# A change to a kernel

A Trainium2 kernel in Tile. Each change is traced through the code before it is run; then its result is given, and at the end why.

## The inputs

From the reference program:

~~~python
D_MODEL = 1024
BATCH = 1
SEQ = 512
DEPTH = 2
HEAD_DIM = 64
ATTN_Q_HEADS = D_MODEL // (2 * HEAD_DIM)
ATTN_KV_HEADS = max(1, ATTN_Q_HEADS // 4)
RET_HEADS = D_MODEL // (2 * HEAD_DIM)
ATTN_WIDTH = ATTN_Q_HEADS * HEAD_DIM
KV_WIDTH = ATTN_KV_HEADS * HEAD_DIM
RET_WIDTH = RET_HEADS * HEAD_DIM
MIX_WIDTH = ATTN_WIDTH + RET_WIDTH
IN_SPLITS = (ATTN_WIDTH,
             ATTN_WIDTH + KV_WIDTH,
             ATTN_WIDTH + 2 * KV_WIDTH,
             ATTN_WIDTH + 2 * KV_WIDTH + RET_WIDTH,
             ATTN_WIDTH + 2 * KV_WIDTH + 2 * RET_WIDTH,
             ATTN_WIDTH + 2 * KV_WIDTH + 3 * RET_WIDTH)
IN_WIDTH = ATTN_WIDTH + 2 * KV_WIDTH + 4 * RET_WIDTH
WINDOW = 128
ATTN_BLOCK = 128
RET_CHUNK = 128
ROPE_THETA = 10000.0
RET_THETA = 10000.0
D_FF = ((8 * D_MODEL // 3 + 127) // 128) * 128
LN_EPS = 1e-5
GN_EPS = 1e-6
DEEPNORM_ALPHA = (2 * DEPTH) ** 0.25
DEEPNORM_BETA = (8 * DEPTH) ** -0.25
DEPTH_2 = 1
N_META = 16
A_HEADS = 4
A_DK = 64
def setup_inputs(seed=0):
    out = dict(first_inputs(seed))
    for name, value in second_inputs(seed + 1).items():
        if name != "x":
            out[name + "_2"] = value
    return out
def setup_inputs(seed=0):
    import zlib
    import numpy as np
    out = dict(_drawn_inputs(seed))
    spreads = {}
    factors = {'attn_sinks': 8.0,
     'ffn1_norm_2': 4.47,
     'a_q_norm_2': 5.986,
     'a_k_norm_2': 6.563,
     'a_subln_2': 7.926,
     'b_kv_norm_2': 8.0,
     'b_q_norm_2': 8.0,
     'ffn2_norm_2': 8.0}
    for name, (base, spread) in spreads.items():
        noise = np.random.default_rng([zlib.crc32(name.encode()), seed]).standard_normal(out[name].shape)
        drawn = base * np.exp(spread * noise) if base else spread * noise
        out[name] = __import__('jax').numpy.asarray(drawn.astype(out[name].dtype))
    for name, factor in factors.items():
        out[name] = (out[name] * factor).astype(out[name].dtype)
    return out
~~~

## The kernel

This version passes the check below. Parts that the changes do not touch are left out, as marked.

~~~python
import math
from collections import deque
from contextlib import ExitStack
import numpy as np
import concourse.bass as bass
import concourse.tile as tile
from concourse import mybir
from concourse._compat import with_exitstack
F32 = mybir.dt.float32
F32R = mybir.dt.float32r
I32 = mybir.dt.int32
AF = mybir.ActivationFunctionType
OP = mybir.AluOpType
PSUM = bass.MemoryType.PSUM
ALPHA = 4.0 ** 0.25
NPT = 6
SIDE = 2
SP = 2
# ... lines 19 to 24 stand in the diff
def beside(c):
    if c == 1:
        return [[], [0, 1, 2, 3], [4, 5, 6, 7], []], 4
    if c == len(CHUNKS) - 1:
        return [[], [], [], [0, 1]], 2
    return [[2 * j, 2 * j + 1] for j in range(4)], 2
def stepped(c, j):
    return c > 1 or j > 0
NEG = -1.0e30
GROUPS = ("T", "V", "more", "K1", "ya", "ic")
TAKEN = -3.0e38
class Step:
    def __init__(self, part, heavy, run, after, ready, frees):
        self.part, self.heavy, self.run, self.after, self.ready, self.frees = part, heavy, run, after, ready, frees
        self.issued, self.end = False, 0.0
class Weights:
    RAW = 4
    def __init__(self, nc, pool, kinds, src, plan, scalar, lo_engines):
        self.nc, self.pool, self.src = nc, pool, src
        self.plan, self.scalar, self.lo_engines = plan, scalar, lo_engines
        self.parts, r = [], 0
        for k in kinds:
            if k == "S0":
                pair, r = (r, r + 1), r + 2
            if k == "W":
                self.parts.append((k, (r,)))
                r += 1
            else:
                self.parts.append((k, pair))
        self.n_raw = r
        self.raw, self.arrives, self.spent, self.user = {}, {}, set(), {}
        for i, (k, rs) in enumerate(self.parts):
            for x in rs:
                self.user[x] = i
        self.ready, self.pending, self.chain = {}, [], {}
        self.n_dma = self.n_prep = self.n_get = 0
        self.free = deque(("own", f"w{i}") for i in range(4))
        self.lent, self.used = set(), {}
        self.fence = self.scr = None
        self.scr_last = []
    def lend(self, group, *tiles):
        self.lent.add(group)
        for t in tiles:
            if isinstance(t, tuple):
                self.free.append((group, t))
# ... lines 70 to 86 left out
        w = self.pool.tile([128, 1024], F32, name="wraw", tag="wraw", bufs=self.RAW)
# ... lines 88 to 100 left out
    def _add(self, part, heavy, run, after=(), ready=0.0, frees=()):
# ... lines 102 to 104 left out
    def pump(self, n=1, force=False):
        for _ in range(n):
# ... lines 107 to 115 left out
            soon = self.plan.t["P"] + SB
# ... lines 117 to 128 left out
    def _begin(self, i, kind, rs, slot):
# ... lines 130 to 140 left out
        at = max(self.arrives[r] for r in rs)
        raw = [self.raw.get(r) for r in rs]
        ch = self.chain
        def split(src, n, after=(), frees=(), ready=0.0):
            h = self._add(i, False, lambda: self.scalar.activation(hi[:, :n], src, AF.Copy), after, ready)
            return self._add(i, True, lambda e: e.tensor_sub(lo[:, :n], src, hi[:, :n]), [h], 0.0, frees)
        if kind == "W":
            split(raw[0], 1024, (), rs, at)
        elif kind == "S0":
            ch["lo"] = split(raw[0], 1024, (), (), at)
        elif kind == "SA":
            a, b = raw
            scr = self.scr
            one = self._add(i, True, lambda e: e.tensor_sub(scr[:, 512:], a[:, :512], b[:, :512]), self.scr_last, at)
            two = self._add(i, True, lambda e: e.tensor_add(b[:, :512], b[:, :512], b[:, 512:]), [one], at)
# ... lines 156 to 166 left out
    def advance(self, upto=-1):
        t = self.plan.t
        more = True
        while more:
            more = False
            for s in self.pending:
# ... lines 173 to 176 left out
                if not must and ready > t["P"]:
# ... lines 178 to 180 left out
                if s.heavy:
                    on_v = max(t["V"], t["L"]) + 1.1 < max(t["G"], t["L"]) + 2.3
                    if not must and far and t["V" if on_v else "G"] > t["P"] + LB:
                        continue
                elif not must and far and t["S"] > t["P"] + SB:
# ... lines 186 to 215 left out
        slot, hi, lo = self.ready.pop(i)
# ... lines 217 to 226 left out
class Job:
    def __init__(self, steps=None, kind="light", ready=0.0, rank=1):
        self.steps, self.kind, self.ready, self.rank, self.cond = steps, kind, ready, rank, None
        self.end = {}
class Plan:
# ... lines 232 to 236 left out
        self.used, self.before, self.slots, self.psum = {}, {}, {}, set()
# ... lines 238 to 273 left out
    def op(self, e, us, writes, reads, shared=False):
        start = max(self.t[e], self.t["L"]) if shared else self.t[e]
        spans = []
        for ap, w in [(a, True) for a in writes] + [(a, False) for a in reads]:
# ... lines 278 to 284 left out
            for q0, q1, d0, d1, end, ew, ee in self.used.get(name, ()):
                if (w or ew) and q0 < p0 + pn and p0 < q1 and d0 < c1 and c0 < d1:
                    if ee != e:
                        start = max(start, end + self.LAG)
                    elif e != "P" and ew and not w:
# ... lines 290 to 300 left out
class Room:
    owner = {}
    def __init__(self, plan, pool, words, name, n):
        self.plan, self.pool, self.words, self.name = plan, pool, words, name
# ... lines 305 to 315 left out
    def take(self, shape, dtype):
        now = self.plan.t["P"]
# ... lines 318 to 335 left out
    def __init__(self, plan, pool, psum=False):
        self.plan, self.pool, self.psum = plan, pool, psum
# ... lines 338 to 343 left out
class Engine:
    def __init__(self, plan, key, engine):
        self.plan, self.key, self.engine = plan, key, engine
    def __getattr__(self, name):
        f = getattr(self.engine, name)
        def call(*args, **kw):
# ... lines 350 to 360 left out
            for a in writes[-1:] if self.key == "P" else writes + reads:
# ... lines 362 to 365 left out
            if self.key == "P":
# ... lines 367 to 375 left out
def build(ctx, tc, t, out, stop=None, dbg=None):
    nc = tc.nc
    ctx.enter_context(tc.manual_schedule())
    plan = Plan()
    V, S, G, PE = (Engine(plan, k, e) for k, e in zip("VSGP", (nc.vector, nc.scalar, nc.gpsimd, nc.tensor)))
    const = Pool(plan, ctx.enter_context(tc.tile_pool(name="const", bufs=1)))
    main = Pool(plan, ctx.enter_context(tc.tile_pool(name="main", bufs=1)))
    wpool = Pool(plan, ctx.enter_context(tc.tile_pool(name="weights", bufs=1)))
    ps = Pool(plan, ctx.enter_context(tc.tile_pool(name="ps", bufs=1, space=PSUM)), True)
    accs, ss, ms = Room(plan, ps, 512, "acc", 4), Room(plan, ps, 512, "s", 2), Room(plan, ps, 512, "m", 2)
    tmps, smalls = Room(plan, main, 528, "tmp", 7), Room(plan, main, 16, "small", 9)
    def want(room, *shapes, spare=0):
        n = len(shapes)
        while True:
            if room.count() < n + spare:
                yield lambda: room.count() >= n + spare
                continue
            at = room.when(n)
            if at <= plan.t["P"] + 0.2:
                break
            yield at
        r = [room.take(u, F32) for u in shapes]
        return r[0] if n == 1 else r
    def have(room, shape=(128, 512), dtype=F32):
        while True:
            until(lambda: room.count() > 0)
            at, now = room.when(1), plan.t["P"]
            if at <= now + 0.2:
                break
            if not run_due():
                idle(min([at] + [due(j) for j in eligible() if due(j) > now]))
        return room.take(shape, dtype)
# ... lines 408 to 415 left out
    B, C = Ctx(), Ctx()
    B.x, B.h = ("xh", "xl"), ("Qa", "Qb")
    C.zo = 16
    def newx(tags):
        return [main.tile([128, 8, 528], F32R, name="x", tag=g) for g in tags]
    X = newx(B.x)
# ... lines 422 to 445 left out
    def split_x(k, half):
        yield there[k, half]
        c = slice(256 * half, 256 * half + 256)
        z = Z[:, k, 16 + c.start:16 + c.stop]
        S.activation(X[0][:, k, c], z, AF.Copy)
        yield
        either(256).tensor_sub(X[1][:, k, c], z, X[0][:, k, c])
    def load_rest():
# ... lines 454 to 457 left out
        nc.gpsimd.dma_start(Z[:, :, 0:16], t["meta"])
# ... lines 459 to 464 left out
    B.jobs, B.lanes, B.side, B.norm = [], 2, 1, {}
    def spawn(steps, kind="light", rank=1):
        job = Job(steps, kind, max(plan.cur.end.values(), default=0.0) + plan.LAG, rank)
        B.jobs.append(job)
        return job
    def eligible():
        pick = []
        for kind, lanes in (("light", 99), ("heavy", B.lanes), ("side", B.side), ("slow", 1)):
            pick += sorted((j for j in B.jobs if j.kind == kind), key=lambda j: j.rank)[:lanes]
        return [j for j in pick if j.cond is None or j.cond()]
    def step(job):
        job.cond, job.end = None, {}
        last, plan.cur = plan.cur, job
        k = next(job.steps, False)
        plan.cur = last
        if k is False:
            B.jobs.remove(job)
# ... lines 482 to 489 left out
    def due(j):
        at = j.ready
        if j.kind == "slow":
            at = max(at, plan.t["V"] - SLOW)
        if j.rank > 1:
            at = max(at, plan.t["V"] - BACK, plan.t["S"] - BACK)
        return at
    def run_due():
        ran = False
        while True:
            for j in eligible():
                if due(j) <= plan.t["P"]:
# ... lines 502 to 510 left out
    def idle(upto):
        n = int((upto - plan.t["P"]) * WARM / 0.118)
        rooms = [r for r in (ms, ss, accs) if r.open and r._at(r.open[0]) <= plan.t["P"]]
# ... lines 514 to 519 left out
        plan.t["P"] = max(plan.t["P"], upto)
    def until(done):
        while not done():
            W.advance()
            W.pump()
            if not run_due() and not done():
                idle(min(due(j) for j in eligible()))
    def drain():
        until(lambda: not B.jobs)
# ... lines 529 to 542 left out
    class Norm:
        def __init__(self, kind, halves, g=None, b=None, rms=None, xo=0):
            self.kind, self.halves, self.g, self.b, self.rms, self.xo = kind, halves, g, b, rms, xo
            self.zo = C.zo
# ... lines 547 to 552 left out
        def less(self, m):
            if self.kind == "rms" or self.c is None:
                return False
            self.full.add(m)
            until(lambda: self.shift not in B.jobs)
            return True
        def _acc(self, m, h):
# ... lines 560 to 562 left out
            if self.kind != "rms" and m not in self.full:
                yield lambda: self.shift not in B.jobs
                either(n).tensor_sub(z, z, self.c[:, c0:c1])
                yield
            if self.kind == "both":
                q = yield from want(tmps, (128, n))
# ... lines 569 to 585 left out
            q = self.s2[:, c0:c1] if first else (yield from want(tmps, (128, n)))
            S.activation(q, z, AF.Square)
            if self.kind != "rms":
# ... lines 589 to 605 left out
        def z(self, m, *halves):
            if self.s2 is None:
                if self.kind == "both":
                    self.s2 = have(ss, (128, 4, 8))
                elif self.kind == "ln":
                    lt = main.tile([128, 2, 528], F32, name="lt", tag="V")
                    self.s1, self.s2 = lt[:, 0], lt[:, 1]
                else:
                    self.s2 = have(tmps, (128, 528))
            if self.kind != "rms" and m == 0 and self.c is None:
                self.wait = list(halves)
                return
            if self.kind != "rms" and self.c is None:
                self.c = have(tmps, (128, 512), F32R)
                self.shift = spawn(self.first_mean(), rank=0)
                for h in self.wait:
                    spawn(self._acc(0, h), rank=1 + h)
            for h in halves:
                spawn(self._acc(m, h), rank=1 + h)
        def toks(self, half):
            c0, c1 = self.halves[half]
            return [(c, min(128, c1 - c)) for c in range(c0, c1, 128)]
        def stats(self, half):
            tk = self.toks(half)
# ... lines 630 to 634 left out
            if self.kind == "both":
                S1, S1g, S1b, S2, S2g = (self.s2[:, 2 * half:2 * half + 2, j] for j in (0, 1, 2, 4, 5))
# ... lines 637 to 639 left out
                for i, (c, w) in enumerate(tk):
                    for j, u in sums:
                        PE.matmul(p[:w, j, i, 0:2], u[:, c:c + w], ones, start=True, stop=True)
                S1, S2 = (p[:, j, 0:nt, 0] for j in range(2))
            if self.kind == "rms":
                if short < 128:
                    V.memset(v, 1.0)
                V.tensor_scalar(v[:, :full], S2[:, :full], 1.0 / 1024, 1e-6, op0=OP.mult, op1=OP.add)
                if full < nt:
                    V.tensor_scalar(v[:short, full:], S2[:short, full:], 1.0 / 1024, 1e-6, op0=OP.mult, op1=OP.add)
            else:
                mu = st[:, 5]
                V.tensor_scalar(mu, S1, 1.0 / 1024, None, op0=OP.mult)
                V.tensor_mul(a, mu, mu)
                V.scalar_tensor_tensor(v, S2, 1.0 / 1024, a, op0=OP.mult, op1=OP.subtract)
                V.tensor_scalar(v, v, 1e-5, None, op0=OP.add)
            rsqrt(v, nt, out=r)
            if self.kind != "rms":
                yield
                V.tensor_mul(mr, r, mu)
            if self.kind == "both":
                q, b, u = st[:, 6], st[:, 7], st[:, 8]
                V.tensor_mul(q, mu, S1g)
                V.scalar_tensor_tensor(q, q, -2.0, S2g, op0=OP.mult, op1=OP.add)
                V.scalar_tensor_tensor(q, a, tot[:, 0:1], q, op0=OP.mult, op1=OP.add)
                V.scalar_tensor_tensor(b, mu, tot[:, 1:2], S1b, op0=OP.mult, op1=OP.add)
                V.tensor_mul(u, r, q)
                V.scalar_tensor_tensor(u, b, 2.0, u, op0=OP.mult, op1=OP.add)
                V.tensor_mul(u, u, r)
                V.tensor_scalar(u, u, 1.0 / 1024, tot[:, 2:3], op0=OP.mult, op1=OP.add)
                rsqrt(u, nt, out=R)
            if self.kind != "both":
                drop(p)
            self.st = r, mr, R
        def bcast(self, half):
            c0, c1 = self.halves[half]
            n = c1 - c0
            rows = self.st[:{"rms": 1, "ln": 2, "both": 3}[self.kind]]
            ps_ = yield from want(ms, *[(128, 512)] * ((len(rows) + 1) // 2))
            if len(rows) < 3:
                ps_ = [ps_]
            for k, r in enumerate(rows):
                for i, (c, w) in enumerate(self.toks(half)):
                    o = (k % 2) * n + c - c0
                    PE.matmul(ps_[k // 2][:, o:o + w], r[:w, i:i + 1].to_broadcast([w, 128]), identf[:w, :w],
# ... lines 685 to 691 stand in the diff
            z = self.zs(k, half)
            y = z
            if self.kind != "rms":
                V.tensor_mul(z, z, p[0])
                V.tensor_sub(z, z, p[1])
                yield
                S.activation(z, z, AF.Identity, scale=self.g[:, k:k + 1], bias=self.b[:, k:k + 1])
            if self.kind != "ln":
                yield
                y = yield from want(tmps, (128, n))
                V.scalar_tensor_tensor(y, z, self.rms[:, k:k + 1], p[-1], op0=OP.mult, op1=OP.mult)
                yield
            d = slice(c0 + self.xo, c1 + self.xo)
            S.activation(x[0][:, k, d], y, AF.Copy)
            yield
            either(n).tensor_sub(x[1][:, k, d], y, x[0][:, k, d])
            if self.kind != "ln":
                drop(y)
            self.done[half].add(k)
            if len(self.done[half]) == 8:
                drop(*self.banks[half])
        def run(self, half, x):
            yield lambda: self.taken[half] == 8
            if self.taken == [8, 8] and self.c is not None:
                drop(self.c)
                self.c = None
            yield from self.stats(half)
            if half == 1 and self.kind != "ln":
                drop(self.s2)
# ... lines 721 to 728 stand in the diff
        z = Z[:, m, C.zo + c0:C.zo + c1]
        if first and C.alpha is not None:
            V.scalar_tensor_tensor(z, z, C.alpha, p[:, :c1 - c0], op0=OP.mult, op1=OP.add)
        else:
            V.tensor_add(z, z, p[:, :c1 - c0])
        drop(p)
    def project(kind, kts, act, whole, first, norm=None, x=None, early=(), more=0, tail=3, hold=None, sink=None):
        n = len(kts)
        def mult(p, w, i, c0, c1, stop):
            mm3(p[:, :c1 - c0], (w[0][:, i], w[1][:, i]), act(kts[i], c0, c1), i == 0, stop)
        def run(m, w, c0, c1):
            p = have(accs)
            less = norm is not None and norm.less(m)
            for i in range(n):
                mult(p, w, i, c0, c1, i == n - 1 and not less)
                tick()
            if less:
                PE.matmul(p[:, :c1 - c0], minus[:, 0:1].to_broadcast([128, 128]), norm.c[:, c0:c1], start=False, stop=True)
            into_z(m, c0, c1, p, first)
            if sink is not None:
                sink(m, c0, c1)
        split = 8 - tail if norm is not None else 8
        m0 = 0
        later = []
        if early:
            m0 = 4 + more
            c0, c1 = whole[0]
            ws = [W.get(kind, (n, 128)) for _ in range(4)]
            hold(0)
            pp = [have(accs) for _ in range(4)]
            for ei, es in enumerate(early):
                if ei == len(early) - 1:
                    for _ in range(more):
                        hold(-1)
                        ws.append(W.get(kind, (n, 128)))
                        pp.append(have(ss))
                        for e in early[:-1]:
                            for i in e:
                                mult(pp[-1], ws[-1], i, c0, c1, False)
                                tick()
                    drain()
                elif ei:
                    hold(ei)
                for m in range(len(ws)):
                    for i in es:
# ... lines 774 to 797 left out
        spawn(norm.run(0, x), rank=0)
        B.norm = {h: (lambda k, h=h: k in norm.done[h]) for h in range(2)}
        def rest():
            yield lambda: 0 in norm.pr
            for m in later:
                norm.z(m, 1)
                yield plan.t["P"] + 0.7
# ... lines 805 to 809 left out
        spawn(norm.run(1, x), rank=0)
    class Turned:
# ... lines 812 to 814 left out
        def work(self, k, x, source, halves):
# ... lines 816 to 818 left out
            if source == "Z":
                y = [Z[:, i, C.zo + c0:C.zo + c2] for i in (k, k + 4)]
            else:
                y = yield from want(tmps, (128, c2 - c0), (128, c2 - c0))
                for i in range(2):
                    either(2 * n).tensor_add(y[i], x[0][:, k + 4 * i, c0:c2], x[1][:, k + 4 * i, c0:c2])
                yield
            t = yield from want(tmps, (128, 2, n))
            (b11, b12), (b21, b22) = ((u[:, :n], u[:, n:]) for u in y)
            for i in range(2):
                if i == 0:
                    either(n).tensor_sub(t[:, 0], b12, b11)
                    yield
                    either(n).tensor_sub(t[:, 1], b22, t[:, 0])
                else:
                    either(n).tensor_sub(t[:, 0], b22, b12)
                    either(n).tensor_sub(t[:, 1], t[:, 1], b21)
                yield
                for u in range(2):
                    S.activation(self.t[1 + 2 * i + u][0][:, k], t[:, u], AF.Copy)
                yield
                for u in range(2):
                    either(n).tensor_sub(self.t[1 + 2 * i + u][1][:, k], t[:, u], self.t[1 + 2 * i + u][0][:, k])
            drop(t)
            if source != "Z":
                drop(*y)
    def parts_of(a, n):
        f = a.shape[1]
        return ([a[:, i:i + 4 * n].rearrange("p (a b) -> p a b", a=4) for i in range(0, f - 4 * n + 1, 4 * n)],
                [a[:, i:i + 1024] for i in range(0, f - 1023, 1024)])
    def turned1(n):
        k1, ya = (blk.tile([128, 2048], F32R, name="turned", tag=g) for g in ("K1", "ya"))
        s0, s1, y0 = (blk.tile([128, 1024], F32R, name="turned", tag=g) for g in ("sg0", "sg1", "yr0"))
        pt = main.tile([128, 3072], F32R, name="turned", tag="pt")
        (a, p), (b, q), (c, r) = (parts_of(u, n) for u in (k1, ya, pt))
        return Turned([(a[0], a[1]), (b[0], b[1])], [(c[0], c[1]), tuple(parts_of(u, n)[0][0] for u in (s0, s1))],
                      [tuple(p), tuple(q), tuple(r[:2]), (s0, s1)], [(r[2], y0)],
                      blk.tile([128, 1024], F32, name="sums", tag="decay"))
    def turned2(n):
        va = blk.tile([128, 16 * n], F32R, name="turned", tag="va")
        ic = blk.tile([128, 8 * n], F32R, name="turned", tag="ic")
        pt = main.tile([128, 8 * n], F32R, name="turned", tag="pt")
        (a, p), (b, q), (c, r) = (parts_of(u, n) for u in (va, ic, pt))
        return Turned([(a[0], a[1]), (a[2], a[3])], [(b[0], b[1]), (c[0], c[1])],
                      [tuple(p[:2]), tuple(p[2:4]), tuple(q[:2]), tuple(r[:2])], [],
                      blk.tile([128, 1024], F32, name="sums", tag="tb"))
    def ffn(halves, x, norm, newx, turned, source, sink=None, first=((0, 1, 2, 3),)):
        whole = [(halves[0][0], halves[-1][1])]
# ... lines 867 to 872 stand in the diff
        W.scr = T.scr
        W.lend("more", *T.more)
        gates, H = {}, {}
        def finish(m, dst, s, h, c0, c1):
            S.activation(dst[:, 0, m, c0:c1], h, AF.Copy)
            yield
            either(c1 - c0).tensor_sub(dst[:, 1, m, c0:c1], h, dst[:, 0, m, c0:c1])
            drop(h)
        def gate(i, dst, pa, pu, c0, c1):
            n = c1 - c0
            s, h = yield from want(tmps, (128, n), (128, n))
            S.activation(s, pa[:, :n], AF.Silu)
            drop(pa)
            yield
            V.scalar_tensor_tensor(h, s, 0.5, pu[:, :n], op0=OP.mult, op1=OP.mult)
            drop(pu, s)
            yield
            yield from finish(i, dst, s, h, c0, c1)
        def mult_x(p, w, k, c0, c1):
            mm3(p[:, :c1 - c0], (w[0][:, k], w[1][:, k]), (x[0][:, k, c0:c1], x[1][:, k, c0:c1]), k == 0, k == 7)
            tick()
        def up(m, i, dst, ws, c0, c1):
            pp = []
            for j in range(2):
                if j == len(ws):
                    ws.append(W.get("W", (8, 128)))
                p = have(accs)
                for k in range(8):
                    mult_x(p, ws[j], k, c0, c1)
                pp.append(p)
            gates.setdefault(m, []).append(spawn(gate(i, dst, *pp, c0, c1)))
        def first_ups(features, dst):
            ws, pp = [], {}
            accs.also = [ss]
            for half, groups in ((0, first), (1, [[0, 1], [2, 3]])):
                c0, c1 = halves[half]
                for group in groups:
                    for j in group:
                        if j == len(ws):
                            ws.append(W.get("W", (8, 128)))
                        pp[j] = have(accs)
                    for k in range(8):
                        normed(half, k)
                        for j in group:
                            mult_x(pp[j], ws[j], k, c0, c1)
                    for j in group:
                        if j % 2:
# ... lines 920 to 922 left out
                            if half:
# ... lines 924 to 926 left out
        def block(k0, half):
            c0, c1 = halves[half]
            return [u[:, k0:k0 + 4, c0:c1] for u in x]
        def seven(m, i, dst, beside):
            b11, b12, b21, b22 = block(0, 0), block(0, 1), block(4, 0), block(4, 1)
            (c0, _), (_, c2) = halves
            s, u, q = (have(tmps, (128, 2, n)) for _ in range(3))
# ... lines 934 to 938 left out
            def then(f, *after):
                def steps():
                    yield lambda: not any(j in B.jobs for j in after)
                    f()
                return spawn(steps(), rank=0)
# ... lines 944 to 950 left out
            pa = have(accs)
# ... lines 952 to 954 left out
            pb = have(accs)
            mult(pb, w1, 0, T.t[2], True)
            j2 = then(over(q[:, 0], s[:, 0], pb, OP.add), j1)
            until(lambda: j1 not in B.jobs)
# ... lines 959 to 964 left out
            pc = have(accs)
# ... lines 966 to 969 left out
            pd = have(accs)
# ... lines 971 to 973 left out
            pe = have(accs)
# ... lines 975 to 977 left out
            until(lambda: j5 not in B.jobs)
# ... lines 979 to 981 left out
            def rest():
# ... lines 983 to 987 left out
                yield lambda: j3 not in B.jobs and j6 not in B.jobs
# ... lines 989 to 993 left out
            gates[m] = [spawn(rest(), rank=0)]
            next(beside)
            W.pump(4)
        def ready(c):
            until(lambda: not any(j in B.jobs for m in CHUNKS[c] for j in gates.get(m, ())))
        def down(p, w, w0, c, c0, c1, start, stop):
            for i in range(len(CHUNKS[c])):
                mm3(p[:, :c1 - c0], (w[0][:, w0 + i], w[1][:, w0 + i]),
                    (H[c][:, 0, i, c0:c1], H[c][:, 1, i, c0:c1]), start and i == 0, stop and i == len(CHUNKS[c]) - 1)
                tick()
        def downs(c, ms, per):
            w = None
            for i, m in enumerate(ms):
                if i == 0:
                    ready(c)
                    w = W.get("W", (8, 128))
                if i == (len(ms) + 1) // 2:
                    yield
                for c0, c1 in whole:
                    p = have(accs)
                    down(p, w, i * len(CHUNKS[c]), c, c0, c1, True, True)
                    into_z(m, c0, c1, p, c == 0)
            if w is not None:
                W.done(w)
            while True:
                yield
        jobs = [spawn(T.work(k, x, source, halves), rank=2) for k in range(4)]
        last = len(CHUNKS) - 1
        for c, features in enumerate(CHUNKS):
            if c == last:
                W.take_back("V")
            H[c] = dst = main.tile([128, 2, 4, 528], F32R, name="H", tag=B.h[c % 2])
            if c == 0:
                first_ups(features, dst)
                continue
            runs, per = beside(c)
            for j, m in enumerate(features):
                run = downs(c - 1, runs[j], per)
                if stepped(c, j):
                    if jobs:
                        until(lambda: not any(u in B.jobs for u in jobs))
                        jobs = []
                        accs.also = [ss, ms]
                        W.lend("V", main.tile([128, 1, 2, 1024], F32R, name="lent", tag="V"))
                    seven(m, j, dst, run)
                else:
                    ws = []
                    for c0, c1 in whole:
                        up(m, j, dst, ws, c0, c1)
                    W.done(*ws)
                    W.pump(4)
        accs.also = []
# ... lines 1046 to 1051 stand in the diff
                if 0 not in ws:
                    ws[0] = W.get("W", (8, 128))
            elif m not in ws:
                ws[m] = W.get("W", (8, 128))
            p = have(accs)
            less = norm is not None and norm.less(m)
            if m < 2:
                down(p, ws[0], 4 * m, last, c0, c1, True, not less)
            else:
                down(p, ws[m], 0, last - 1, c0, c1, True, False)
                down(p, ws[m], 4, last, c0, c1, False, not less)
            if less:
                PE.matmul(p[:, :c1 - c0], minus[:, 0:1].to_broadcast([128, 128]), norm.c[:, c0:c1], start=False, stop=True)
            into_z(m, c0, c1, p, False)
            if sink is not None:
                sink(m, c0, c1)
        for m in range(2):
            for c0, c1 in whole:
                final(m, c0, c1)
            if norm is not None:
                norm.z(m, 0, 1)
        W.done(ws[0])
        if norm is None:
            for m in range(2, 8):
                final(m, *whole[0])
                W.done(ws[m])
            return
        for m in range(2, 8):
            final(m, *norm.halves[0])
            norm.z(m, 0)
        spawn(norm.run(0, newx), rank=0)
        B.norm = {h: (lambda k, h=h: k in norm.done[h]) for h in range(2)}
        for m in range(2, 8):
            final(m, *norm.halves[1])
            norm.z(m, 1)
            W.done(ws[m])
        spawn(norm.run(1, newx), rank=0)
    h1 = [(0, 256), (256, 512)]
    def cut(a):
        return lambda k, c0, c1: (a[0][:, k, c0:c1], a[1][:, k, c0:c1])
    def lnparams(l, i):
        o = (l * 3 + i) * 16
        return lnp[:, o:o + 8], lnp[:, o + 8:o + 16]
    def dump():
        drain()
        nc.sync.dma_start(dbg, Z)
    def tok_group(kpu, ncols, nu, x, toks, passes, evac, before=None, halves=False):
        ws = [None] * nu
        for pi, ts in enumerate(passes):
            pp = {i: have(accs) for i in ts}
# ... lines 1102 to 1143 left out
        B.pt = main.tile([128, NPT // 2, 2, 512], F32R, name="pt", tag="pt")
        B.pts = list(range(NPT // 2))
        B.pz = [0, 1]
# ... lines 1147 to 1154 left out
    def rotated(p, kind, i, nh, dst, scale, flag, key, v=None):
        a, b = yield from want(tmps, (128, nh, 64), (128, nh, 64))
# ... lines 1157 to 1178 left out
    def mixer1(l, x, norm):
# ... lines 1180 to 1195 left out
        B.attn, B.lanes = 0, 3
        def attn(n, g):
# ... lines 1198 to 1205 left out
            es = yield from want(tmps, (128, 2, 256), (128, 2, 256), spare=SP)
            sk = sink[:, l, 4 * g:4 * g + 4]
            for hp in range(2):
# ... lines 1209 to 1219 left out
                if hp == 0:
                    yield "P"
# ... lines 1222 to 1272 left out
        def retention(hf, RT, vv, sg):
# ... lines 1274 to 1279 left out
            def part(h, pi, order):
# ... lines 1281 to 1287 left out
                u = yield from want(tmps, (128, 512), spare=SP)
# ... lines 1289 to 1324 left out
                if h % 2 == 0:
                    st["ot"] = yield from want(tmps, (128, 512))
# ... lines 1327 to 1333 left out
        def group_norm(hf, pr, ot, sg):
            sm = yield from want(smalls, (128, 16))
            mu, v = sm[:, 0:8], sm[:, 8:16]
            d, q = yield from want(tmps, (128, 8, 64), (128, 8, 64))
# ... lines 1338 to 1343 left out
            V.tensor_reduce(mu, pv, axis=mybir.AxisListType.X, op=OP.add)
# ... lines 1345 to 1350 left out
            V.tensor_reduce(v, q, axis=mybir.AxisListType.X, op=OP.add)
# ... lines 1352 to 1387 left out
        tok_group(2, 512, 4, x, tok1, all4, R1[1], before=lambda: until(lambda: "attn" in ready))
        tok_group(2, 512, 4, x, tok1, all4, R1[2], before=lambda: until(lambda: ("pv", 0) in ready))
# ... lines 1390 to 1397 left out
        B.x, B.h = B.h, B.x
        X = newx(B.x)
        def hold(i):
            if i:
                until(lambda: (("y", 3 + i) if i > 0 else ("pv", 1)) in ready)
                return
            until(lambda: all(("y", f) in ready for f in range(4)))
            W.lend("ya", blk.tile([128, 1, 2, 1024], F32R, name="lent", tag="ya"))
        W.fence = W.after(8)
        project("W", list(range(8)), cut(Y), [(0, 512)], True, norm, X, early=[[0, 1, 2, 3], [4], [5], [6], [7]],
                more=MORE, tail=TAIL, hold=hold)
        return X
# ... lines 1410 to 1413 left out
    def bias_prep():
        yield plan.t["P"] + 60.0
        rb, oneh, vrs = yield from want(tmps, (33, 8), (33, 384), (8, 384))
        V.memset(rb, 1.0)
        nc.gpsimd.dma_start(rb[:32], t["relb"])
        nc.gpsimd.dma_start(oneh, t["onehot"])
        yield plan.t["P"] + 10.0
        p = yield from want(ms, (128, 512))
        PE.matmul(p[:8, :384], rb, oneh, start=True, stop=True)
        V.tensor_copy(vrs, p[:8, :384])
        drop(p, rb, oneh)
        yield
        nc.gpsimd.dma_start(vr1, vrs)
        drop(vrs)
        nc.gpsimd.dma_start(vr.rearrange("p h x -> p (h x)"),
                            bass.AP(tensor=vr1.tensor, offset=vr1.offset, ap=[[0, 128], [1, 3072]]))
    vr1 = dram.tile([8, 384], F32, name="vr1")
    vr = dram.tile([128, 8, 384], F32, name="vr")
    def both_prep():
        g, b = lnparams(1, 2)
        u = yield from want(tmps, (128, 8, 4))
        V.memset(u, 0.0)
        V.memset(wts[:, :, 0:4:3], 1.0)
        V.tensor_mul(wts[:, :, 1], g, g)
        V.tensor_mul(wts[:, :, 2], g, b)
        V.tensor_copy(u[:, :, 0:2], wts[:, :, 1:3])
        V.tensor_mul(u[:, :, 2], b, b)
        yield
        p = yield from want(ss, (128, 512))
        for m in range(8):
            PE.matmul(p[:, 0:4], ones[:, 0:1].to_broadcast([128, 128]), u[:, m], start=m == 0, stop=m == 7)
        V.tensor_scalar(tot[:, 0:1], p[:, 0:1], 1.0, None, op0=OP.mult)
        V.tensor_scalar(tot[:, 1:2], p[:, 1:2], -1.0, None, op0=OP.mult)
        V.tensor_scalar(tot[:, 2:3], p[:, 2:3], 1.0 / 1024, 1e-6, op0=OP.mult, op1=OP.add)
        drop(p, u)
    def meta_stats():
        q, v = yield from want(tmps, (128, 8, 16), (128, 16))
        S.activation(q, Z[:, :, 0:16], AF.Square)
        yield
        V.tensor_reduce(v, q.rearrange("p k t -> p t k"), axis=mybir.AxisListType.X, op=OP.add)
        yield
        p = yield from want(ss, (128, 512))
        PE.matmul(p[:16, 0:2], v, ones, start=True, stop=True)
        w = q[:16, 0, 0:1]
        V.tensor_scalar(w, p[:16, 0:1], 1.0 / 1024, 1e-6, op0=OP.mult, op1=OP.add)
        r = rsqrt(w, 1, 16, q[:16, 0, 1:2])
        yield
        PE.matmul(p[:, 16:32], r.to_broadcast([16, 128]), identf[:16, :16], start=True, stop=True)
# ... lines 1462 to 1471 stand in the diff
    tot = main.tile([128, 3], F32, name="tot")
    C.alpha = ALPHA
    h2 = [(0, 264), (264, 528)]
    splits = {(k, h): spawn(split_x(k, h), rank=h) for h in range(2) for k in range(8)}
    B.norm = {h: (lambda k, h=h: splits[k, h] not in B.jobs) for h in range(2)}
    spawn(load_rest())
    for l in range(2):
        ffn(h1, X, Norm("ln", h1, *lnparams(l, 0)), X0 := newx(B.x), turned1, "Z",
            first=((0, 1, 2, 3),) if l else ((0,), (1,), (2,), (3,)))
        X = X0
        if l == 0:
            spawn(bias_prep())
        if stop == f"ffn{l}":
            return show(Z)
        X = mixer1(l, X, Norm("ln", h1, *lnparams(l, 1)))
        if stop == f"mix{l}":
            return show(Z)
        X0 = newx(B.x)
        if l == 0:
            ffn(h1, X, Norm("ln", h1, *lnparams(l, 2)), X0, turned1, "Z")
            X = X0
            if stop == f"two{l}":
# ... lines 1494 to 1507 stand in the diff
    blk = Pool(plan, ctx.enter_context(tc.tile_pool(name="block2", bufs=1)))
    gains = blk.tile([128, 7], F32, name="gains")
    gq = blk.tile([128, 4], F32, name="gq")
    ga_q, ga_k, g_sub, g_kv, g_lat = gq[:, 0:1], gains[:, 1:2], gq[:, 1:2], gains[:, 3:5], gq[:, 2:4]
    far = blk.tile([128, 8], F32, name="far")
    lam = blk.tile([128, 4], F32, name="lam")
    neg_lam = lam[:, 3:4]
    tri = blk.tile([128, 128], F32, name="tri")
    def prep2():
        yield plan.t["P"] + 30.0
        nc.gpsimd.dma_start(gains, t["gains"])
        nc.gpsimd.dma_start(tri, t["tri"])
        nc.gpsimd.dma_start(far, bass.AP(tensor=t["relb"].tensor, offset=t["relb"].offset + 31 * 8,
                                         ap=[[0, 128], [1, 8]]))
        lv = yield from want(tmps, (128, 4, 64))
        nc.gpsimd.dma_start(lv, bass.AP(tensor=t["lamv"].tensor, offset=t["lamv"].offset,
                                        ap=[[0, 128], [64, 4], [1, 64]]))
        yield plan.t["P"] + 10.0
        V.tensor_scalar(gq[:, 0:1], gains[:, 0:1], 0.125, None, op0=OP.mult)
        V.tensor_scalar(gq[:, 1:2], gains[:, 2:3], 0.8, None, op0=OP.mult)
        V.tensor_scalar(gq[:, 2:4], gains[:, 5:7], 1.0 / 16, None, op0=OP.mult)
        V.tensor_mul(lv[:, 0], lv[:, 0], lv[:, 1])
        V.tensor_mul(lv[:, 2], lv[:, 2], lv[:, 3])
        V.tensor_reduce(lam[:, 0:2], lv[:, 0:4:2], axis=mybir.AxisListType.X, op=OP.add)
        drop(lv)
        yield
        S.activation(lam[:, 0:2], lam[:, 0:2], AF.Exp)
        yield
        V.tensor_sub(lam[:, 2:3], lam[:, 1:2], lam[:, 0:1])
        V.tensor_scalar(lam[:, 3:4], lam[:, 2:3], -0.2, None, op0=OP.add)
    def bias_table(h0):
        tb = blk.tile([128, 4, 256], F32, name="tb", tag="tb")
        nc.gpsimd.dma_start(tb, bass.AP(tensor=vr.tensor, offset=vr.offset + h0 * 384 + 127,
                                        ap=[[8 * 384 - 1, 128], [384, 4], [1, 256]]))
        return tb
    def width(n):
        return 144 + 128 * n
    def pieces(n):
        return [(0, width(n))] if n < 3 else [(0, 272), (272, 528)]
    def regions(n):
        w = width(n)
        return ([(0, w - 256, None)] if w > 256 else []) + [(max(0, w - 256), w, max(0, 256 - w))]
    tokp = [(128 * i, 128) for i in range(4)] + [(512, 16)]
    tokq = [(16 + 128 * i, 128) for i in range(4)]
    def mixer2(x, norm):
# ... lines 1553 to 1556 left out
        B.lanes, B.side = 3, SIDE
# ... lines 1558 to 1578 left out
        iwT = have(tmps, (8, 512))
# ... lines 1580 to 1593 left out
        pp = [have(accs) for _ in range(4)]
# ... lines 1595 to 1603 left out
        for j in range(5):
# ... lines 1605 to 1607 left out
            p = have(accs)
# ... lines 1609 to 1616 left out
        def index_weights():
            yield lambda: not any(j in B.jobs for j in evs)
# ... lines 1619 to 1626 left out
        def index(n):
# ... lines 1628 to 1642 left out
            for h in range(8):
                e = yield from want(tmps, (128, w), spare=SP)
# ... lines 1645 to 1654 left out
                yield "P"
# ... lines 1656 to 1673 left out
        def indexed():
            until(lambda: all(("idx", n) in ready for n in range(4)))
        def ev_norm(dst, g, key, rows):
            def steps(i, p, d):
# ... lines 1678 to 1680 left out
                a = (yield from want(tmps, (128, 8, 64)))[:n]
# ... lines 1682 to 1684 left out
                V.tensor_reduce(v, a, axis=mybir.AxisListType.X, op=OP.add)
# ... lines 1686 to 1705 left out
        B.scored = B.valued = 0
        left = [4] * 4
        def attn_a(n, h):
# ... lines 1709 to 1713 left out
            if n:
                es = yield from want(tmps, (128, w), (128, w), spare=SP)
            else:
                es = yield from want(tmps, (128, 2, w), spare=SP)
                es = [es[:, 0], es[:, 1]]
            for m in range(2):
                r = slice(64 * m, 64 * m + 64)
                last = -NEG
                cuts = sum(len([1 for r0, r1, _ in regions(n) if max(r0, a) < min(r1, b)]) for a, b in pieces(n))
                j = 0
                for a, b in pieces(n):
# ... lines 1725 to 1727 left out
                    for ra, rb_, c in regions(n):
# ... lines 1729 to 1734 left out
                        V.tensor_tensor_reduce(es[m][:, lo:hi], s[:, lo - a:hi - a], b_in, -1.0, last,
                                               OP.add, OP.min, o)
                        last = o
# ... lines 1738 to 1782 left out
        def sub_norm(n):
            o = oa[:, n]
            sm = yield from want(smalls, (128, 16))
            q = yield from want(tmps, (128, 4, 128))
# ... lines 1787 to 1789 left out
            V.tensor_reduce(v, q, axis=mybir.AxisListType.X, op=OP.add)
# ... lines 1791 to 1819 left out
        def latent_key(i, p):
# ... lines 1821 to 1823 left out
            a = (yield from want(tmps, (128, 256)))[:n]
# ... lines 1825 to 1848 left out
        for h in range(4):
            w = W.get("W", (8, 128))
            p = have(accs)
# ... lines 1852 to 1864 left out
        B.latents = 0
        def latent(n, hp):
# ... lines 1867 to 1873 left out
            a = yield from want(tmps, (128, 2, 256))
# ... lines 1875 to 1907 left out
        def attn_b(np_, h):
# ... lines 1909 to 1914 left out
                Y["B"] = main.tile([128, 2, 4, 512], F32R, name="yB", tag=B.h[1])
# ... lines 1916 to 1918 left out
            if np_:
                *es, bm = yield from want(tmps, *[(128, 528)] * 3, spare=SP)
                es_ = es + [bm]
            else:
                e, bm = yield from want(tmps, (128, 528), (128, 528), spare=SP)
# ... lines 1924 to 1931 left out
            for m, n in enumerate(ns):
# ... lines 1933 to 1936 left out
                last = -NEG
# ... lines 1938 to 1940 left out
                for a, b in pieces(n):
# ... lines 1942 to 1945 left out
                    for ra, rb_, c in regions(n):
# ... lines 1947 to 1951 left out
                        V.tensor_tensor_reduce(e[:, lo:hi], s[:, lo - a:hi - a], b_in, -1.0, last,
                                               OP.add, OP.min, o)
                        last = o
# ... lines 1955 to 2016 left out
        B.lanes = LANES
        ss.also, ms.also = [accs], [accs]
        until(lambda: B.valued == 16)
        cv = blk.tile([128, 2, 5, 512], F32R, name="cv", tag="va")
        for i, (c, n) in enumerate(tokp):
            p = have(accs)
# ... lines 2023 to 2028 left out
        until(lambda: all(("ya", n) in ready for n in range(4)) and B.latents == 8)
        ss.also, ms.also = [], []
        def hold(i):
            if i:
                until(lambda: all(("y", p, max(i - 1, 0)) in ready for p in range(2)))
        X = newx((B.x[1], B.h[0]))
        B.x, B.h = (B.x[1], B.h[0]), (B.x[0], B.h[1])
        W.fence = W.after(8)
        project("W", list(range(8)), lambda k, c0, c1: [Y["AB"[k // 4]][:, u, k % 4, c0:c1] for u in range(2)],
                [(0, 512)], True, norm, X, early=[[0, 1, 2, 3], [4], [5], [6], [7]], more=MORE, tail=TAIL, hold=hold)
        return X
    spawn(prep2())
    X0 = newx(B.x)
    ffn(h2, X, Norm("rms", h2, rms=rmp[:, 8:16]), X0, turned2, "X")
    X = X0
    if stop == "bffn":
        return show(Z)
    C.zo = 16
    X = mixer2(X, Norm("rms", h1, rms=rmp[:, 16:24]))
# ... lines 2048 to 2051 left out
    ffn(h1, X, None, None, turned2, "X", sink=store)
# ... lines 2053 to 2055 left out
def lay_out(inputs):
# ... lines 2057 to 2061 left out
    def put(w, kind="W"):
# ... lines 2063 to 2067 left out
    def ffn(wa, wu, wd):
# ... lines 2069 to 2089 left out
        last = len(CHUNKS) - 1
        down(last, [0, 1])
        both = np.r_[rows(last - 1), rows(last)]
        for m in range(2, 8):
            put(wd[both, m * 128:m * 128 + 128])
    half = np.r_[0:64:2, 1:64:2]
    slots = [p + 4 * g for p in range(4) for g in range(2)]
# ... lines 2097 to 2099 left out
    def mix(l):
# ... lines 2101 to 2105 left out
        for hf in range(2):
            hs = range(4 * hf, 4 * hf + 4)
            group(w[:, np.concatenate([o + h * 64 + half for o in (768, 1280) for h in hs])], 2)
# ... lines 2109 to 2145 left out
    lnp = np.stack([np.stack([f[f"ln{i}_{q}"] for q in "gb"], 1) for i in (1, 2, 3)], 1)
# ... lines 2147 to 2150 left out
    d["meta"] = ft(f["meta_tokens_2"])
# ... lines 2152 to 2203 left out
~~~

## The check

Each version is built for the chip and then run in the instruction-level simulator with its race detector on. The run must end, and the outputs must be finite and agree with the reference within bounds. A version can fail by a data race, a semaphore race, a deadlock, NaN or inf, wrong values, a read of memory that it has not written, or a refusal by the build. The simulator fills memory that was never written with NaN and refuses most reads of bytes that still belong to an earlier tile. Tile gives a tile its slot at its first write; tiles of one tag take their slots in the order in which the code first writes them, while other ready work may be reordered; a deadlock over slots is found when the kernel is built. The race detector takes semaphore waits and drains, with what follows from them, as order. Queue order serves between TensorE's matmuls and transposes, except in the row-tile case below; on another engine it does not order a compute instruction's write after an earlier compute instruction's read, whatever the distance. It also counts as data races, when nothing orders them, two engines on one PSUM bank and 32-partition quadrant, reads included; two matmuls from different row tiles of one tiling mode into one bank and quadrant; and two Pool instructions in which different Q7 cores both read or both write the same 16 partitions, the cores being counted from each operand's start partition. A wait on an engine's compute instruction covers its earlier compute instructions. Most reads of SBUF or PSUM bytes last written under another tensor's name are refused, padding included.

## Change 1, to the kernel above

~~~diff
--- before.py
+++ after.py
@@ -19,6 +19,7 @@
 SLOW, BACK, RA, AHEAD, SB, LB = 2, 1.6, 0, 2, 0, 0
 LANES = 4
 MORE, TAIL, WARM = 1, 3, 0.8
+PACE = {"ln": 1.1, "rms": 0.7, "both": 1.5}
 GAMMA = [1.0 - 2.0 ** (-5.0 - h) for h in range(8)]
 EARLY = 2
 CHUNKS = [[0, 1]] + [list(range(2 + 4 * c, 6 + 4 * c)) for c in range(5)]
@@ -685,7 +686,8 @@
                               start=True, stop=True)
             self.banks[half] = ps_
             self.pr[half] = [ps_[k // 2][:, (k % 2) * n:(k % 2) * n + n] for k in range(len(rows))]
-        def apply(self, half, x, k):
+        def apply(self, half, x, k, at):
+            yield at
             c0, c1 = self.halves[half]
             n = c1 - c0
             p = self.pr[half]
@@ -721,8 +723,9 @@
             yield
             yield from self.bcast(half)
             yield
+            at = max(plan.t["P"], plan.t["V"]) - 0.8
             for k in range(8):
-                spawn(self.apply(half, x, k), rank=RA)
+                spawn(self.apply(half, x, k, at + PACE[self.kind] * k), rank=RA)
     def normed(half, k):
         until(lambda: half not in B.norm or B.norm[half](k))
     def into_z(m, c0, c1, p, first):
@@ -867,6 +870,7 @@
         if whole[0][1] > 512:
             whole = halves
         n = halves[0][1] - halves[0][0]
+        C.last = False
         T = turned(n)
         W.take_back(*GROUPS)
         assert W.idle(*GROUPS)
@@ -1046,6 +1050,7 @@
         W.fence = W.after(7) if norm is not None else None
         W.lend("T", *T.spare)
         ready(last)
+        C.last = True
         ws = {}
         def final(m, c0, c1):
             if m < 2:
@@ -1462,10 +1467,13 @@
         S.activation(mb, p[:, 16:32], AF.Copy)
         drop(p, q, v)
     def meta_apply(x):
-        y = have(tmps, (128, 8, 16))
+        yield lambda: C.last and meta not in B.jobs
+        y = yield from want(tmps, (128, 8, 16))
         V.tensor_mul(y, Z[:, :, 0:16], mb[:, None, :].to_broadcast([128, 8, 16]))
         V.tensor_mul(y, y, rmp[:, 0:8, None].to_broadcast([128, 8, 16]))
+        yield
         S.activation(x[0][:, :, 0:16], y, AF.Copy)
+        yield
         V.tensor_sub(x[1][:, :, 0:16], y, x[0][:, :, 0:16])
         drop(y)
     wts = main.tile([128, 8, 4], F32, name="wts")
@@ -1494,14 +1502,16 @@
                 return show(Z)
     spawn(both_prep())
     mb = main.tile([128, 16], F32, name="mb")
-    spawn(meta_stats())
+    meta = spawn(meta_stats())
+    C.last = False
+    of_meta = spawn(meta_apply(X0))
     n3 = Norm("both", h1, *lnparams(1, 2), rms=rmp[:, 0:8], xo=16)
     ffn(h1, X, n3, X0, turned1, "Z")
     X = X0
     C.alpha, C.zo = None, 0
     W.take_back(*GROUPS)
     assert W.idle(*GROUPS)
-    meta_apply(X)
+    until(lambda: of_meta not in B.jobs)
     st1.close()
     if stop == "one":
         return show(Z)
~~~

### Trace

1. The hunks, in the diff's order.
- `PACE`: a module dict with keys `ln`, `rms`, `both`. No memory.
- `Norm.apply`: gains the argument `at` and yields it first. It later touches Z, X, the `ms` banks and a `tmps` slot.
- `Norm.run`: computes `at` and gives each k its own start.
- `ffn` start: `C.last = False`.
- `ffn` after `ready(last)`: `C.last = True`.
- `meta_apply`: becomes a generator with a condition, `want` in place of `have`, and two bare yields. It touches Z columns 0:16, `mb`, `rmp`, one `tmps` slot and X columns 0:16 (tags of `B.x`).
- Before the `n3` ffn: `meta`, `C.last = False`, `of_meta = spawn(meta_apply(X0))`.
- After it: the call becomes `until(lambda: of_meta not in B.jobs)`.

2. `PACE[self.kind]`. The printed constructors pass "ln", "rms" and "both", and all three are keys. `kind` is never another string, and `ffn(h1, X, None, ...)` has no norm. Closed.

3. `spawn(self.apply(half, x, k, at + PACE[self.kind] * k), rank=RA)`. The argument is evaluated at the call, so no late binding mixes the k values. For "both" with at = T the starts are T, T+1.5, ..., T+6.0 (k=4), ..., T+10.5 (k=7). For "ln" the last is T+7.7. A yielded number is an established form: `yield plan.t["P"] + 60.0`. How `step` stores it is left out, but `due` begins with `at = j.ready`, and `want` also yields numbers.

4. Can paced applies stop something for ever? They hold `self.banks[half]` until `len(self.done[half]) == 8`. In "both" there are 3 rows, so `(3 + 1) // 2 = 2` banks, which is all of `ms` (2). `bcast(1)` therefore waits until half 0 has applied k = 0..7. Does apply of half 0 need anything that half 1 holds? It wants one `tmps` slot, while `run(1)` holds no `ms` bank at its `want`, because `want` takes all its slots together or none. `until` moves time on with `idle(min(due(j) for j in eligible()))`, so a start time in the future is reached. No cycle.

5. Could work that follows read unnormalised X because an apply is later? `first_ups` calls `normed(half, k)` before each k, which waits for `k in norm.done[h]`. The add to `done` stands after `either(n).tensor_sub(x[1]...)`. Both halves are consumed this way in the first chunk, before any `downs` writes Z through `into_z`. So all 16 applies have been issued before Z changes. `apply` reads Z through `self.zs`, and the constructor fixes `self.zo = C.zo`, so setting `C.zo = 0` while applies of half 1 are pending does not shift them if `zs` uses it; that body is left out and unchanged. The body of `Turned.work` before its reads is also left out.

6. The bytes that delayed applies read: `g` and `b` come from `lnp`, the rms gain from `rmp`, and rows from the `ms` banks. Does any of these lie in `blk` of the first block, closed by `st1.close()`? The banks belong to `ps`. `lnp` and `rmp` are used in both blocks: `rmp[:, 8:16]` serves the ffn after the close. Applies delayed beyond the close stay safe on these. `self.c` is dropped in `run` before stats and is not read by `apply`.

7. Now `meta_apply`, the riskier part. It writes X0, and X0 was made by `X0 = newx(B.x)`. Mixer1 did `B.x, B.h = B.h, B.x` and then `X = newx(B.x)`, so X and X0 share both tags with bufs=1. Is the first write of X0 issued before the last read of X? If it were, and a later read of X waited for work behind that write, the slot could not be released. Readers of X in the ffn are `mult_x`, `block` inside `seven`, and `T.work`. The generator's first action is `yield lambda: C.last and meta not in B.jobs`.

8. Values of `C.last` by hand: True after the mixer loop's last ffn, then `C.last = False` before the spawn, then False again at ffn start. The chunks are [0,1], [2..5], ..., [18..21], six in all. The loop ends at c = 5 after `seven(21, 3, ...)`, and only then come `ready(last)` and True. By then all `seven` matmuls are issued, and the `T.work` jobs were awaited by `until(lambda: not any(u in B.jobs for u in jobs))` at the first stepped feature. `ready(last)` also waits for the gates of 18..21.

9. Are there readers of X after True? `final` multiplies `ws` by `H[...]`, optionally `minus` by `norm.c`. `_acc`, `stats` and `bcast` use Z, sums and `st`. H uses `B.h`, not `B.x`. None reads X, so the slot of X is released by instructions already issued. The suspicion of a slot cycle closes on `C.last = True` standing after `ready(last)`.

10. Overlap inside X0: n3 has `xo=16`, so its applies write columns 16:272 and 272:528, and meta writes 0:16. They are disjoint. Either may be the first write of X0; both act on the same tile.

11. Is Z[:, :, 0:16] still the meta tokens? `into_z` writes from `C.zo + c0` = 16 upward, and the applies in place use the same origin. `C.zo` becomes 0 only after the ffn, and the next write with zo = 0 is in the second block's ffn, after the new `until`. The values are those the removed call would have read.

12. Who writes `mb`? `meta_stats` ends with `S.activation(mb, p[:, 16:32], AF.Copy)`, 16 columns. The condition `meta not in B.jobs` holds only after that job has finished issuing. The name `meta` is bound before the generator is first stepped. Tile then supplies the S to V wait. The operands are SBUF, fp32 or F32R, on VectorE and ScalarE, legal as in the removed body.

13. The slot `y`: `want(tmps, (128, 8, 16))` gives 128 words of 528. It is held over two bare yields, whose resumption depends on time alone, and `drop(y)` follows the last use. `want` holds nothing while it waits. With `norm.c`, `_acc` temporaries and `y` competing for 7 slots, each other holder ends without needing `y`. Not a deadlock.

14. Does a job blocked on `C.last` hurt a wait? `drain()` waits for `not B.jobs` and would hit an empty `min` if only `of_meta` were left. The printed calls of `drain` are in `project` (mixers) and `dump`. The job lives from before the n3 ffn to just after it, where no printed line drains. Here the other waits are for particular jobs, a room count or `norm.done`, and none of them needs the blocked job. `light` has 99 lanes, so the blocked job displaces nobody.

15. `until(lambda: of_meta not in B.jobs)` may pump weights between `take_back` and `st1.close()`. Could a step use the old `W.scr`, which is in the closing pool? `W.fence = W.after(7)` covers exactly the seven final weights (ws[0], ws[2..7]); the body that honours the fence is left out. Moreover the job becomes eligible before all those finals, so it should be long finished and the loop body not entered. No failure is shown here.

16. After it: the next ffn reads x columns 0:264, which include 0:16. They are issued by the `until`, and Tile orders PE behind V and S. Closed.

17. Weighing. The pacing changes only issue times, and completion is still gated by `done`. The riskiest new access is the early write of X0 columns 0:16 into the slot of X, and `C.last = True` after `ready(last)` closes it. The remaining doubt is the left-out pump, fence and `step` code. The forecast is that the check passes.

Verdict before the run: it passes the check (chance of passing: 90 in 100).

### Result

The version passed the check. It also gave the right result on a Trainium2 chip.

## Why change 1 passed

A near version deadlocked:

~~~text
DeadlockException: Deadlock detected!
Tile wraw_16690 (needed by I-16691, InstDMACopy from kernel.py::89) is waiting for a slot of tag 'wraw' (without tag= or offset=, a tile's tag is its name) of pool 'weights' (bufs=4); all of that tag's slots are held by wraw_16144, wraw_16281, wraw_16322, wraw_16353.
Tile x_16305 (needed by I-16511, InstActivation from kernel.py::351) is waiting for a slot of tag 'xh' of pool 'main' (bufs=1); all of that tag's slots are held by x_15626.
If the tiles on a line above must be live at the same time, raise bufs= for their tag or give some of them another tag.
  line 2206, in kernel: with tile.TileContext(nc) as tc:
~~~

From that version to this one:

~~~diff
--- before.py
+++ after.py
@@ -871,4 +871,5 @@
             whole = halves
         n = halves[0][1] - halves[0][0]
+        C.last = False
         T = turned(n)
         W.take_back(*GROUPS)
@@ -1050,4 +1051,5 @@
         W.lend("T", *T.spare)
         ready(last)
+        C.last = True
         ws = {}
         def final(m, c0, c1):
@@ -1466,5 +1468,5 @@
         drop(p, q, v)
     def meta_apply(x):
-        yield lambda: meta not in B.jobs
+        yield lambda: C.last and meta not in B.jobs
         y = yield from want(tmps, (128, 8, 16))
         V.tensor_mul(y, Z[:, :, 0:16], mb[:, None, :].to_broadcast([128, 8, 16]))
@@ -1502,4 +1504,5 @@
     mb = main.tile([128, 16], F32, name="mb")
     meta = spawn(meta_stats())
+    C.last = False
     of_meta = spawn(meta_apply(X0))
     n3 = Norm("both", h1, *lnparams(1, 2), rms=rmp[:, 0:8], xo=16)
~~~

The risky place is the now early write of X0. Before the n3 ffn, `X0 = newx(B.x)` reuses the two tags of mixer1's X, in a pool with `bufs=1`. X is read until the last `seven`, through `mult_x` and `block`; `T.work` has source "Z" in this ffn, and its printed operands come from Z. `meta_apply` writes X0 columns 0:16, and its first action is `yield lambda: C.last and meta not in B.jobs`. `C.last = True` stands after the chunk loop and `ready(last)`. From there the matmuls of `final` read only H, weights, `minus` and `norm.c`, and `into_z` reads Z and PSUM, so nothing printed after it reads X.

The near version yields only `lambda: meta not in B.jobs`, so the write can be issued in mid-ffn. Its message says so: `x_16305`, needed by the activation I-16511, waits for tag `xh` held by `x_15626`. That activation is likely `S.activation(x[0][:, :, 0:16], y, AF.Copy)`. I-16691, a weight DMA, waits for one of four `wraw` slots. Those are likely held because later X readers and weight preparation stand behind the blocked ScalarE instruction. The four hunks hold the write back.

The rule of one slot per `bufs=1` tag, given at first write in code order, comes from the check's text and the message. Paced applies stay safe because `normed` waits on `norm.done`.

The trace in hindsight. The forecast was right. Steps 7 to 9 decided it: shared tags, `C.last` by hand, and no reader of X after `ready(last)`; the near version's message names this same slot. Step 7 is wrong in one point: it lists `T.work` among the readers of X, but this ffn passes "Z" as the source, so the printed lines take its operands from Z; the last readers are still those of `seven`, and the conclusion stands. Step 6 says that `lnp` is used in both blocks, but the printed norms of the second block use only `rmp`, so the lifetime of `lnp` past `st1.close()` was not shown. Step 5 rested partly on the left-out body of `zs`, and step 15 on the left-out code that honours the fence and on the guess that the job "should be long finished"; step 3 left the storing of a yielded number to unseen lines of `step`. The pass settles these doubts for this build: no slot cycle, no stale read and no endless wait arose from them. The chip run gave the right result too. The trace named no second fault.

To carry over. When a write into a tile that reuses a `bufs=1` tag is moved into a job that may run earlier, find the last issued reader of the old tile and check that the job's condition becomes true only after it, with any flag left by an earlier call cleared first.
